# A change to a kernel

A Trainium2 kernel in Tile. Each change is traced through the code before it is run; then its result is given, and at the end why.

## The inputs

From the reference program:

~~~python
D_MODEL = 1024
BATCH = 1
SEQ = 512
DEPTH = 2
N_MIXERS = 2
N_A = (DEPTH + 1) // 2
N_B = DEPTH // 2
D_RNN = D_MODEL
LRU_BLOCKS = 16
LRU_BW = D_RNN // LRU_BLOCKS
LRU_CONV = 4
LRU_C = 8.0
RWKV_N = 64
RWKV_H = D_MODEL // RWKV_N
R_DECAY = 64
R_AAA = 64
R_GATE = 160
GN_EPS = 64e-5
D_FF = 3 * D_MODEL
FFN_CONV = 3
RMS_EPS = 1e-6
kernel_name = 'hybrid_rglru_rwkv7_convffn'
_drawn_inputs = setup_inputs
def setup_inputs(seed: int = 0) -> dict:
    key = jax.random.key(seed)
    ks = iter(jax.random.split(key, 48))
    f32 = jnp.float32
    nrm = lambda shape, scale: jax.random.normal(next(ks), shape, f32) * scale
    uni = lambda shape, lo, hi: jax.random.uniform(next(ks), shape, f32, lo, hi)
    d = D_MODEL
    u_a = uni((N_A, D_RNN), 0.9, 0.999)
    a_init = u_a ** (1.0 / LRU_C)
    return {
        'x': nrm((BATCH, SEQ, d), 1.0),
        'lru_norm': 1.0 + nrm((N_A, d), 0.02),
        'lru_w_in': nrm((N_A, d, 2 * D_RNN), d ** -0.5),
        'lru_b_in': nrm((N_A, 2 * D_RNN), 0.01),
        'lru_conv_w': nrm((N_A, LRU_CONV, D_RNN), LRU_CONV ** -0.5),
        'lru_conv_b': nrm((N_A, D_RNN), 0.01),
        'lru_gate_w': nrm((N_A, 2, LRU_BLOCKS, LRU_BW, LRU_BW), LRU_BW ** -0.5),
        'lru_gate_b': nrm((N_A, 2, LRU_BLOCKS, LRU_BW), 0.01),
        'lru_lambda': jnp.log(a_init) - jnp.log1p(-a_init),
        'lru_w_out': nrm((N_A, D_RNN, d), D_RNN ** -0.5),
        'lru_b_out': nrm((N_A, d), 0.01),
        'rwkv_norm': 1.0 + nrm((N_B, d), 0.02),
        'rwkv_mix': uni((N_B, 6, d), 0.0, 1.0),
        'rwkv_w_rkv': nrm((N_B, 3, d, d), d ** -0.5),
        'rwkv_w0': uni((N_B, d), -5.0, -1.0),
        'rwkv_w1': nrm((N_B, d, R_DECAY), d ** -0.5),
        'rwkv_w2': nrm((N_B, R_DECAY, d), 0.1 * R_DECAY ** -0.5),
        'rwkv_a0': nrm((N_B, d), 0.1),
        'rwkv_a1': nrm((N_B, d, R_AAA), d ** -0.5),
        'rwkv_a2': nrm((N_B, R_AAA, d), 0.1 * R_AAA ** -0.5),
        'rwkv_g1': nrm((N_B, d, R_GATE), d ** -0.5),
        'rwkv_g2': nrm((N_B, R_GATE, d), R_GATE ** -0.5),
        'rwkv_k_k': 0.85 + nrm((N_B, d), 0.05),
        'rwkv_k_a': 1.0 + nrm((N_B, d), 0.05),
        'rwkv_r_k': nrm((N_B, RWKV_H, RWKV_N), 0.1),
        'rwkv_ln_w': 1.0 + nrm((N_B, d), 0.02),
        'rwkv_ln_b': nrm((N_B, d), 0.01),
        'rwkv_w_out': nrm((N_B, d, d), d ** -0.5),
        'ffn_norm': 1.0 + nrm((DEPTH, d), 0.02),
        'ffn_w_up': nrm((DEPTH, d, 2 * D_FF), d ** -0.5),
        'ffn_conv_w': nrm((DEPTH, FFN_CONV, D_FF), FFN_CONV ** -0.5),
        'ffn_conv_b': nrm((DEPTH, D_FF), 0.01),
        'ffn_w_down': nrm((DEPTH, D_FF, d), D_FF ** -0.5),
        'final_norm': 1.0 + nrm((d,), 0.02),
    }
def setup_inputs(seed=0):
    import zlib
    import numpy as np
    out = dict(_drawn_inputs(seed))
    spreads = {}
    factors = {'lru_norm': 3.71,
     'lru_gate_b': 8.0,
     'lru_b_out': 16.467,
     'rwkv_norm': 3.418,
     'rwkv_w1': 8.0,
     'rwkv_w2': 8.0,
     'rwkv_a0': 2.97,
     'rwkv_a1': 3.14,
     'rwkv_a2': 3.123,
     'rwkv_k_k': 3.48,
     'rwkv_ln_w': 50.344,
     'rwkv_ln_b': 64.0,
     'ffn_conv_b': 28.751,
     'final_norm': 8.036,
     'ffn_norm': 8.0}
    for name, (base, spread) in spreads.items():
        noise = np.random.default_rng([zlib.crc32(name.encode()), seed]).standard_normal(out[name].shape)
        drawn = base * np.exp(spread * noise) if base else spread * noise
        out[name] = __import__('jax').numpy.asarray(drawn.astype(out[name].dtype))
    for name, factor in factors.items():
        out[name] = (out[name] * factor).astype(out[name].dtype)
    return out
~~~

## The kernel

This version passes the check below. Parts that the changes do not touch are left out, as marked.

~~~python
from contextlib import ExitStack
import concourse.bass as bass
import concourse.tile as tile
from concourse import mybir
from concourse.masks import make_identity
F32 = mybir.dt.float32
F32R = mybir.dt.float32r
AF = mybir.ActivationFunctionType
ALU = mybir.AluOpType
AX = mybir.AxisListType
PSUM = bass.MemoryType.PSUM
DRAM = bass.MemoryType.DRAM
NOSYNC = mybir.DependencyInfo(mybir.DependencyClass.NoSync, mybir.DependencyReason.DATA)
P = 128
D = 1024
T = 512
KB = D // P
DFF = 3072
FB = DFF // P
C = 64
NC = T // C
EPS = 1e-6
# ... lines 23 to 40 stand in the diff
    def mm3(self, ps, w, x, start, stop, more=False):
        wh, wl = w
        xh, xl = x
        mm = lambda *a, **kw: self.nc.tensor.matmul(ps, *a, skip_group_check=more, **kw)
        mm(wh, xh, start=start, stop=False)
        mm(wh, xl, start=False, stop=False)
        mm(wl, xh, start=False, stop=stop)
    def push(self, task, lane=0):
        self.tasks[lane].append(task)
    def background(self, n, lane=0):
        tasks = self.tasks[lane]
        self.due[lane] += n
        while self.due[lane] >= 1:
            self.due[lane] -= 1
            while tasks and next(tasks[0], None) is None:
                tasks.pop(0)
    def need(self, what):
        while what not in self.done:
            self.background(1)
    def drain(self):
        for lane, tasks in enumerate(self.tasks):
            while tasks:
                self.background(1, lane)
        self.due = [0, 0, 0]
    def bank(self, name="ps"):
        return self.psum.tile([P, 512], F32, tag="bank", name=name, bufs=8)
    def b4(self, dt, shape, name):
        return self.xsp.tile([P] + list(shape), dt, tag="b4", name=name, bufs=N4)
    def pair(self, name):
        t = self.b4(F32R, (2, T), name)
        return t[:, 0], t[:, 1]
    def split(self, src, hi, lo, dve=False, pin=False):
        put = (self.nc.vector.tensor_copy if dve else self.nc.scalar.copy)(hi, src)
        if pin:
            self.tc.keep_in_program_order(put)
        self.nc.vector.tensor_tensor(lo, src, hi.bitcast(F32), ALU.subtract)
    def plan_weights(self):
# ... lines 78 to 85 stand in the diff
            for g in groups:
# ... lines 87 to 93 stand in the diff
                    a = lambda i, j: piece(up, j * 512, (1 - i) * DFF + n * 256, 4)
                    if n in HALVES:
                        for first, more in (((0, 0), None), ((1, 1), (1, 0)), ((0, 1), None), ((1, 0), (0, 0)), ((1, 1), None)):
                            plan.append((a(*first), 4, True, more and a(*more)))
                    else:
                        for i, j in ((1, 0), (0, 0), (1, 1), (0, 1)):
                            plan.append((a(i, j), 4, False, None))
                self.quads.append(len(plan))
            def dd(row, n):
                for g in range(2):
                    for k in range(0, n, 2):
                        add(dn, row + k * P, g * 512)
            gu(0)
            for six in range(1, 6):
                gu(six)
# ... lines 109 to 125 stand in the diff
        self.n_load = self.n_split = self.n_used = 0
    def weights_load(self, upto):
        while self.n_load < min(upto, len(self.plan)):
# ... lines 129 to 135 stand in the diff
            self.n_load += 1
    def weights_split(self, upto, pin=False):
        while self.n_split < min(upto, len(self.plan)):
            i = self.n_split
            if self.plan[i][2]:
                self.n_split += 1
                continue
            self.weights_load(i + 1)
            raw = self.loaded.pop(i)
            k = self.plan[i][1]
            hi = self.b4(F32R, (k, D // k), f"wh{i}")
            lo = self.b4(F32R, (k, D // k), f"wl{i}")
            for j in range(k) if i == 0 else [slice(0, k)]:
                self.split(raw[:, j], hi[:, j], lo[:, j], pin=pin)
            self.splitted[i] = (hi, lo)
            self.n_split += 1
    def next_weights(self, ahead=2):
        while self.plan[self.n_used][2]:
            self.n_used += 1
        i = self.n_used
        self.weights_load(i + 3)
# ... lines 157 to 159 left out
    def project_gen(self, xs, evac, nob=4, kb=8, kc=2, join=2, early=None, x0=0, ahead=2):
        pss = [self.bank(f"acc{o}") for o in range(nob)]
        n = kb // kc
        for cs in [[c] for c in range(n - join)] + [list(range(max(n - join, 0), n))]:
            first = early and cs[0] == 0
            ws = [self.next_weights(1 if first else ahead) for _ in cs]
            if first:
                (wh, wl), = ws
                for o in range(nob):
                    self.mm3(pss[o], (wh[:, 0, o * P : (o + 1) * P], wl[:, 0, o * P : (o + 1) * P]), xs[0], True, False)
                early()
                self.weights_split(2, pin=True)
            for o in range(nob):
                for c, (wh, wl) in zip(cs, ws):
                    for k in range(1 if first else 0, kc):
                        kk = c * kc + k
                        self.mm3(pss[o], (wh[:, k, o * P : (o + 1) * P], wl[:, k, o * P : (o + 1) * P]),
                                 xs[x0 + kk], kk == 0, kk == kb - 1)
                        if k % 2:
# ... lines 179 to 181 left out
                            half = len(cs) == 2 and 2 * o + 2 == nob and k == kc - 1 and c == cs[-1]
                            yield c + 1 if last else c if half else 0
    def project(self, *args, after=None, rate=2, rate1=0, **kw):
        for c in self.project_gen(*args, **kw):
            self.background(rate)
            self.background(rate1, 1)
            if c and after:
                after(c - 1)
    def setup(self):
        self.tasks, self.due, self.done = ([], [], []), [0, 0, 0], set()
        nc, tc, ctx = self.nc, self.tc, self.ctx
        self.const = ctx.enter_context(tc.tile_pool(name="const", bufs=1))
        self.psum = ctx.enter_context(tc.tile_pool(name="psum", bufs=1, space=PSUM))
        self.xsp = ctx.enter_context(tc.tile_pool(name="xsp", bufs=1))
        dram = ctx.enter_context(tc.tile_pool(name="dram", bufs=1, space=DRAM))
        self.xd = dram.tile([P, KB, T], F32, name="xd")
        self.tgd = dram.tile([160, T], F32, name="tgd")
        c = self.const
        self.x = c.tile([P, KB, T], F32, tag="x", name="x", bufs=1)
        c.tile([P, 24], F32, name="pad")
        self.ident = c.tile([P, P], F32, name="ident")
        make_identity(nc, self.ident)
        self.inv_d = c.tile([P, 1], F32, name="inv_d")
        nc.vector.memset(self.inv_d, 1.0 / D)
        self.mhalf = c.tile([P, 1], F32, name="mhalf")
        nc.scalar.mul(self.mhalf, self.inv_d, -0.5 * D)
        self.pv = c.tile([P, 4 * P], F32, name="pv")
        self.col = {}
        for g, group in enumerate(PARAMS):
            r = 0
# ... lines 212 to 242 stand in the diff
        nc.vector.tensor_scalar(self.om, self.vec("rwkv_mix", 0, 48), -1.0, 1.0, ALU.mult, ALU.add)
        nc.vector.tensor_scalar(self.oka, self.vec("rwkv_k_a", 0, 8), -1.0, 1.0, ALU.mult, ALU.add)
        nc.vector.tensor_scalar(self.nkk, self.vec("rwkv_k_k", 0, 8), -1.0, None, ALU.mult)
        yield 1
    def vec(self, name, i, n=1):
        c = self.col[name] + i
# ... lines 249 to 262 stand in the diff
            nc.scalar.activation(self.sqacc, xb, AF.Square)
        else:
            sq = self.xsp.tile([P, T], F32, tag="sq", name="sq", bufs=3)
            nc.scalar.activation(sq, xb, AF.Square)
            nc.vector.tensor_tensor(self.sqacc, self.sqacc, sq, ALU.add)
    def norm_end(self, rbs):
        nc = self.nc
        ps = self.bank("ssq")
        for b in range(4):
            nc.tensor.matmul(ps[:, b : b + 1], self.sqacc[:, b * P : (b + 1) * P], self.inv_d, start=True, stop=True)
        ms = self.xsp.tile([P, 4], F32, tag="ms", name="ms", bufs=2)
        nc.vector.tensor_scalar(ms, ps[:, :4], EPS, None, ALU.add)
        yield from self.inverse_root(ms, rbs)
    def inverse_root(self, ms, rbs):
        nc = self.nc
        rs = self.rs = self.xsp.tile([P, 4], F32, tag="rs", name="rs", bufs=2)
        nc.gpsimd.tensor_tensor(rs, ms, self.mhalf.to_broadcast([P, 4]), ALU.pow)
        yield 1
        pb = self.bank("rbc")
        for b in range(4):
            nc.tensor.matmul(pb[:, b * P : (b + 1) * P], rs[:, b : b + 1].to_broadcast([P, P]), self.ident, start=True, stop=True)
        rb = self.xsp.tile([P, T], F32, tag="sq", name="rb", bufs=3)
        nc.scalar.copy(rb, pb)
        rbs.append(rb)
# ... lines 287 to 343 stand in the diff
            gl = pool.tile([P, 8, P], F32R, name="gl")
            nsp, sp, hsp, cb2, nb, gbi = (pool.tile([P, 8], F32, name=n) for n in ("nsp8", "sp8", "hsp8", "cb2", "nb", "gbi"))
            half = lambda e: slice(e * 64, e * 64 + 64)
            inorder = {}
            def behind(name, ins):
                if name in inorder:
                    tc.add_manual_dep(ins.ins, inorder[name].ins.name, NOSYNC, reason="tables")
                return ins
            def gate_weights():
                lam = self.vec("lru_lambda", 0, 8)
                y, s, s2 = (pool.tile([P, 8], F32, name=n) for n in ("spy", "sps", "sps2"))
                nc.scalar.activation(y, lam, AF.Abs)
                nc.scalar.activation(y, y, AF.Exp, scale=-1.0)
                nc.vector.tensor_scalar(s, y, 2.0, None, ALU.add)
                nc.vector.reciprocal(s, s)
                nc.vector.tensor_tensor(s, s, y, ALU.mult)
                nc.vector.tensor_tensor(s2, s, s, ALU.mult)
                nc.vector.tensor_scalar(sp, s2, 1.0 / 17, None, ALU.mult)
                yield 1
                for j in range(7, 0, -1):
                    nc.vector.scalar_tensor_tensor(sp, sp, 1.0 / (2 * j + 1), s2, ALU.add, ALU.mult)
                nc.vector.tensor_scalar(sp, sp, 1.0, None, ALU.add)
                yield 1
                nc.vector.tensor_tensor(sp, sp, s, ALU.mult)
                nc.vector.tensor_scalar(sp, sp, 16.0, None, ALU.mult)
                nc.vector.tensor_scalar(s, lam, -8.0, 0.0, ALU.mult, ALU.max)
                nc.vector.tensor_tensor(sp, sp, s, ALU.add)
                nc.vector.tensor_scalar(nsp, sp, -1.0, None, ALU.mult)
                nc.vector.tensor_scalar(hsp, sp, 0.5, None, ALU.mult)
                bu = self.vec("lru_b_in", 8, 8)
                nc.vector.tensor_tensor(cb2, self.vec("lru_conv_w", 0, 8), self.vec("lru_conv_w", 8, 8), ALU.add)
                for j in range(2, 4):
                    nc.vector.tensor_tensor(cb2, cb2, self.vec("lru_conv_w", 8 * j, 8), ALU.add)
                nc.vector.tensor_tensor(cb2, cb2, bu, ALU.mult)
                nc.vector.tensor_tensor(cb2, cb2, self.vec("lru_conv_b", 0, 8), ALU.add)
                nc.vector.tensor_scalar(nb, bu, -1.0, None, ALU.mult)
                yield 1
                for e in range(2):
# ... lines 382 to 410 stand in the diff
                nc.vector.tensor_tensor(u[:, 3:], ps, rbs[0], ALU.mult)
            def gates(b):
                u = us.pop(b)
                xr = t("xr", 3)
                cw = lambda j: self.vec("lru_conv_w", j * 8 + b)
                nc.vector.tensor_scalar(xr, u[:, 0:T], cw(0), cb2[:, b : b + 1], ALU.mult, ALU.add)
# ... lines 417 to 424 left out
                for j, (w, x) in enumerate(((gh, xh), (gh, xl), (gl, xh))):
                    for e in range(2):
                        nc.tensor.matmul(ps[e], w[half(e), b, :], x[half(e)], start=j == 0, stop=j == 2, tile_position=(e * 64, 0))
                yield 1
                r, i, th = t("r", 6), t("i", 9), t("th", 6)
                for e in range(2):
                    h, o = half(e), half(1 - e)
                    behind("exp", nc.scalar.activation(r[h], ps[e][h], AF.Sigmoid, bias=self.vec("lru_gate_b", b)[h]))
                    behind("exp", nc.scalar.activation(i[h], ps[e][o], AF.Sigmoid, bias=gbi[o, b : b + 1]))
                yield 1
                inorder["th"] = behind("exp", nc.scalar.activation(th, r, AF.Tanh, scale=hsp[:, b : b + 1]))
                nc.vector.tensor_tensor(i, i, xr, ALU.mult)
                st[b] = (r, i, th)
                yield 1
            def recur(bs):
                for b in bs:
                    inorder["sqrt"] = behind("th", nc.scalar.activation(st[b][2], st[b][2], AF.Sqrt))
                    nc.vector.tensor_tensor(st[b][1], st[b][1], st[b][2], ALU.mult)
                    yield 1
                for b in bs:
                    r, i, th = st[b]
                    last = behind("sqrt", nc.scalar.activation(r, r, AF.Exp, scale=nsp[:, b : b + 1]))
# ... lines 447 to 452 left out
            def branch(b, ps):
                yn[b] = t("yn", 4)
                nc.vector.tensor_tensor(yn[b], ps, rbs[0], ALU.mult)
            def gated(bs):
                for b in bs:
                    behind("exp", nc.scalar.activation(yn[b], yn[b], AF.Gelu_apprx_tanh, bias=self.vec("lru_b_in", b)))
                    yield 1
                for b in bs:
                    hs = st[b][1]
                    nc.vector.tensor_tensor(hs, hs, yn[b], ALU.mult)
                    if b % 2:
                        oh, ol = self.pair("out")
                    else:
                        ox = pool.tile([P, 2, T], F32R, tag="out", name="out", bufs=4)
                        oh, ol = ox[:, 0], ox[:, 1]
                    self.split(hs, oh, ol)
                    outs[b] = (oh, ol)
# ... lines 470 to 476 stand in the diff
            self.push(recur(range(4)))
            for b in (6, 7):
                self.push(gates(b))
            self.push(recur(range(4, 8)))
            for g in range(2):
                self.project(xs, lambda o, ps: branch(g * 4 + o, ps), rate=1.9)
                self.push(gated(range(g * 4, g * 4 + 4)))
            xs2 = {}
            self.norm_begin()
            def fin(b, ps):
                xb = self.x[:, b, :]
                nc.vector.scalar_tensor_tensor(xb, ps, self.vec("lru_b_out", b), xb, ALU.add, ALU.add)
                xs2[b] = self.norm_block(b, self.vec("ffn_norm", b))
            for g in range(2):
                self.project(outs, lambda o, ps: fin(g * 4 + o, ps), rate=1.7)
        return xs2
    def ffn(self, l, xs, finish, after=None):
        nc, tc = self.nc, self.tc
        last = l == 1
        with tc.tile_pool(name=f"ffn{l}", bufs=1) as pool:
            def t(tag, bufs, dt=F32, n=T):
                return pool.tile([P, n], dt, tag=tag, name=tag, bufs=bufs)
            rbs, norm = [], []
# ... lines 500 to 504 left out
            if last:
                xtok = pool.tile([P, 4, D], F32, name="xtok")
            def by_tokens():
                for b in range(4):
                    for h in range(2):
                        ps = self.bank("xtk")
                        for j in range(4):
                            nc.tensor.transpose(ps[:, j * P : (j + 1) * P], self.x[:, h * 4 + j, b * P : (b + 1) * P], self.ident)
                        nc.scalar.copy(xtok[:, b, h * 512 : (h + 1) * 512], ps)
                        yield 1
            def start(c):
                if c == 0:
                    norm.append(self.norm_end(rbs))
                    next(norm[0])
                elif c == 1:
                    next(norm[0])
                    if last:
                        self.push(by_tokens())
# ... lines 523 to 525 left out
            gain = lambda b: self.vec("ffn_norm", l * 8 + b)
            def operands():
                n1, t2, t3, t4 = sums
                def parts(t, k, f):
                    nc.scalar.copy(t[:, 0, k], f)
                    nc.vector.tensor_tensor(t[:, 1, k], f, t[:, 0, k].bitcast(F32), ALU.subtract)
                stt = nc.vector.scalar_tensor_tensor
                minus = pool.tile([P, 4], F32, name="minus")
                nc.vector.tensor_scalar(minus, self.vec("ffn_norm", l * 8 + 4, 4), -1.0, None, ALU.mult)
                for k in range(4):
                    x1, x2 = self.x[:, k, :], self.x[:, 4 + k, :]
                    d, f = two(t("s", 7)), two(t("s", 7))
                    nc.scalar.mul(d[:, 0], x1[:, H:], gain(k))
                    stt(d[:, 1], x1[:, 0:H], gain(k), d[:, 0], ALU.mult, ALU.subtract)
                    parts(n1, k, d[:, 1])
                    stt(f[:, 0], x2[:, H:], minus[:, k : k + 1], d[:, 1], ALU.mult, ALU.subtract)
                    parts(t2, k, f[:, 0])
                    stt(f[:, 1], x2[:, 0:H], minus[:, k : k + 1], f[:, 0], ALU.mult, ALU.subtract)
                    parts(t4, k, f[:, 1])
                    stt(d[:, 1], x2[:, H:], gain(4 + k), d[:, 0], ALU.mult, ALU.subtract)
                    parts(t3, k, d[:, 1])
                op = {i: [tuple(part[:, h] for part in xs[k + k0][:2]) for k in range(4)]
# ... lines 548 to 552 left out
            def hidden(n):
                if last and n // 2 % 2:
                    if n == 2:
                        self.drain()
# ... lines 557 to 564 left out
            class Pair:
# ... lines 566 to 578 left out
                def room(pair):
                    pair.hid = hidden(pair.n)
                    hids.extend((pair.hid[:, e, 0], pair.hid[:, e, 1]) for e in range(2))
            class Whole(Pair):
                order = (("G0", "U0", "G1", "U1"), ())
                def weights(pair, p):
# ... lines 585 to 607 left out
            class Halves(Pair):
                order = ((1, 5, 6, 2, 7), (3, 4))
                def weights(pair, p):
# ... lines 611 to 677 left out
            def products(upto, more=2):
                while True:
# ... lines 680 to 683 left out
                    if p == "G0" and n + 1 in HALVES:
                        self.weights_load(quads[n + 1] + 4)
# ... lines 686 to 693 left out
            def down(n, b0, blocks, between, then):
                final = n == 11
                pieces = blocks // 2
                for g in range(2):
                    if last:
                        pss = [self.bank(f"acc{o}") for o in range(4)]
                        end = final and g == 1
                        for cs in [range(pieces)] if g else [(i,) for i in range(pieces)]:
# ... lines 702 to 704 left out
                            for b in range(4):
                                s = slice(b * P, (b + 1) * P)
                                for m in (slice(0, 256), slice(256, 512)) if end and b == 3 else (slice(0, 512),):
# ... lines 708 to 715 left out
                                    if cs[-1] == pieces - 1:
# ... lines 717 to 724 left out
                    else:
                        def ev(o, ps):
# ... lines 727 to 729 left out
                            if final:
                                finish(b, room)
                        def hook(c):
                            if not g and c == 0:
                                between()
                            elif not g and c == pieces - 1:
                                then()
                        self.project(hids, ev, kb=blocks, join=2 if g else 1, rate=0.5 if final else 2, after=hook, x0=b0)
            rooms = []
            def room(b):
                if b % 2 == 0:
                    rooms.append(pool.tile([P, 2, 2, T], F32R, tag="xt", name="hx", bufs=4))
                return rooms[-1][:, b % 2, 0], rooms[-1][:, b % 2, 1]
            for n in range(3, 12, 2):
                products((n, 7))
                if n == 11 and not last:
                    self.norm_begin()
                    self.push(self.lora_weights())
                down(n, 2 * n - 6, 4 if n < 11 else 8, lambda: products((n, 4)), lambda: ahead(at[0] + 2))
            if not last:
                after()
# ... lines 751 to 765 stand in the diff
            t = self.b4(F32, (KB, P), "lt")
            scaled(t[:, :, 0:64], wa[:, :, 0:64], v, 3, 64)
            scaled(t[:, :, 64:128], wa[:, :, 64:128], v, 4, 64)
            yield 1
            hi, lo = self.b4(F32R, (KB, P), key), self.b4(F32R, (KB, P), key)
            self.split(t, hi, lo)
# ... lines 772 to 778 stand in the diff
        s = self.b4(F32R, (KB, 2, 64), "g2")
        self.split(t, s[:, :, 0], s[:, :, 1])
        self.lora["g2"] = s
        yield 1
        for key, v in (("g0", self.om), ("g1", mix)):
            t = self.b4(F32, (KB, P), "lt")
            scaled(t, g, v, 5, P)
            yield 1
            hi, lo = self.b4(F32R, (KB, P), key), self.b4(F32R, (KB, P), key)
            self.split(t, hi, lo)
            self.lora[key] = (hi, lo)
            yield 1
    def rwkv(self):
        nc, tc = self.nc, self.tc
        x = self.x
        with tc.tile_pool(name="rbig", bufs=1) as big:
            big.tile([P, 32], F32, name="pad")
            PC = big.tile([P, KB, NC], F32, name="PC")
            selk = big.tile([P, KB, 32], F32, name="selk")
            early = [big.tile([P, 2, 2, T], F32R, tag=f"LT{i}", name=f"early{i}", bufs=1) for i in range(2)]
            again = lambda name, *shape, dt=F32: big.tile([P] + list(shape), dt, tag=name, name=name, bufs=1)
            self.LT, self.big = lambda i: again(f"LT{i}", 32, C), big
            with tc.tile_pool(name="rl", bufs=1) as pool:
# ... lines 802 to 804 left out
            with tc.tile_pool(name="rk", bufs=1) as pool:
                mv = self.rwkv_krv(pool, mk, mr, AR, BK, PC, selk, LTs)
            with tc.tile_pool(name="rch", bufs=1) as pool:
                return self.rwkv_chunks(pool, mv, AR, BK, PC, selk, LTs, again)
    def mix(self, i, cb, at=None, late=False, dve=(False, False)):
        nc, h = self.nc, self.x
        mt = self.xsp.tile([P, T], F32, tag="sq", name="mt", bufs=3)
        v = self.om[:, i * 8 + cb : i * 8 + cb + 1]
        if dve[0]:
            nc.vector.tensor_scalar(mt, h[:, cb, :], v, None, ALU.mult)
        else:
            m = nc.scalar.mul(mt, h[:, cb, :], v)
            if late:
                self.tc.keep_in_program_order(m)
        nc.vector.scalar_tensor_tensor(mt[:, 1:], h[:, cb, : T - 1], self.vec("rwkv_mix", i * 8 + cb), mt[:, 1:], ALU.mult, ALU.add)
        hi, lo = at or self.pair("mix")
        self.split(mt, hi, lo, dve[1])
        return hi, lo
    def mixes(self, i, out):
        for cb in range(len(out), KB):
            out.append(self.mix(i, cb, late=True, dve=(False, True) if i == 0 else (True, False)))
# ... lines 826 to 835 left out
    def rwkv_lora(self, xs):
        nc = self.nc
        self.drain()
        L = self.lora
        w = lambda key, cb: (L[key][0][:, cb, :], L[key][1][:, cb, :])
        ps = {}
        self.mk, rbs = [], []
        norm = self.norm_end(rbs)
        def first(*keys):
            for key in keys:
                ps[key] = self.bank("l" + key)
            for cb in range(KB):
                for key in keys:
# ... lines 849 to 860 left out
                nc.vector.scalar_tensor_tensor(self.x[:, cb, :], self.x[:, cb, :], self.vec("rwkv_norm", cb), rbs[0], ALU.mult, ALU.mult)
# ... lines 862 to 868 left out
        self.first = ps, rb
    def rwkv_lora_k(self, pool, AR, BK, early):
        nc, I = self.nc, self.I
        (ps, rb), mk = self.first, self.mk
        def shifted(cur, old, name):
            f = pool.tile([P, T], F32, tag="lf", name=name, bufs=2)
            g = pool.tile([P, T + 1], F32, tag="lo", name=name, bufs=1)
# ... lines 876 to 887 left out
        nc.vector.scalar_tensor_tensor(self.x[:, 7, :], self.x[:, 7, :], self.vec("rwkv_norm", 7), rb, ALU.mult, ALU.mult)
# ... lines 889 to 895 left out
            f3 = pool.tile([P, T + 1], F32, tag="lo", name="lf3", bufs=1)[0:32]
# ... lines 897 to 905 left out
        def second():
# ... lines 907 to 911 left out
            for name in ("w2", "a2"):
                raw = self.b4(F32, (D,), "l2raw")
# ... lines 914 to 945 left out
        self.drain()
        return mk, mr
    def rwkv_krv(self, pool, mk, mr, AR, BK, PC, selk, LTs):
# ... lines 949 to 962 left out
                nc.gpsimd.tensor_copy(selk[hb, b, e : e + 1], self.vec("rwkv_r_k", b)[hb])
# ... lines 964 to 974 left out
        def prepare(g):
            ssq = self.bank("ssq")
            sqs = []
            for j in range(4):
# ... lines 979 to 984 left out
                sq, pinv, fac, kp = two[:, j % 2], t("pinv", 2), t("fac", 1), t("kp", 1)
# ... lines 986 to 996 left out
                nc.vector.scalar_tensor_tensor(a, a, self.vec("rwkv_k_k", b), bytok(kp), ALU.mult, ALU.mult)
# ... lines 998 to 1010 left out
            pv = pt.rearrange("p (c j w) -> p c j w", c=4, w=32)[:, :, :, 0:2]
# ... lines 1012 to 1067 left out
    def solve(self, H, AR, BK, LTs):
        nc = self.nc
        half = lambda i: slice(i * 64, i * 64 + 64)
# ... lines 1071 to 1079 left out
        for c in range(0, 4, 2):
# ... lines 1081 to 1089 left out
            for h in range(2):
                pv = pvs[h]
# ... lines 1092 to 1101 left out
        X = self.b4(F32, (32, 32), "X")
# ... lines 1103 to 1123 left out
        lo = [slice(q * 64, q * 64 + 32) for q in range(2)]
        hi = [slice(q * 64 + 32, q * 64 + 64) for q in range(2)]
        bank = lambda name: self.bank(name).rearrange("p (u s) -> p u s", s=32)
        for g in range(2):
            us = slice(g * 16, g * 16 + 16)
# ... lines 1129 to 1136 left out
        for g in range(2):
            us = slice(g * 16, g * 16 + 16)
# ... lines 1139 to 1146 left out
    def rwkv_chunks(self, pool, mv, AR, BK, PC, selk, LTs, again):
        nc, tc, I = self.nc, self.tc, self.I
        V = self.x.rearrange("p k t -> p (k t)").rearrange("p (c n) -> p c n", c=4)
        half = lambda i: slice(i * 64, i * 64 + 64)
# ... lines 1151 to 1176 left out
        def groups(n):
# ... lines 1178 to 1227 left out
        def step(n, between):
# ... lines 1229 to 1235 left out
            flat = lambda t: t.rearrange("p i h t -> p i (h t)")
# ... lines 1237 to 1291 left out
        def tail(H, c2):
            y = ytok[H, c2].rearrange("p b (h i) -> p (b h) i", h=2)
            wide = lambda ap: ap.unsqueeze(2).to_broadcast([P, 8, C])
            sm = lambda name: self.xsp.tile([P, 8, C], F32, tag="sq", name=name, bufs=3)
# ... lines 1296 to 1299 left out
            sq = sm("ysq")
# ... lines 1301 to 1338 left out
            bt = self.xsp.tile([P, T], F32, tag="sq", name="bt", bufs=3)
# ... lines 1340 to 1347 left out
        def gate_weights():
            tg, tg2, w, w2 = (self.b4(F32, (n,), "g2raw") for n in (T, T, D, D))
            nc.sync.dma_start(tg, self.tgd[0:P, :])
            nc.sync.dma_start(w, I["rwkv_g2"][0, 0:P])
            for e in range(3):
                r = slice(e * 32, e * 32 + 32)
                nc.sync.dma_start(tg2[r], self.tgd[P:160, :])
                nc.sync.dma_start(w2[r], I["rwkv_g2"][0, P:160])
            for _ in range(6):
                yield 1
            tgs = self.pair("tgs")
            self.split(tg, *tgs)
            yield 1
            ts, ws = self.b4(F32R, (T,), "tgs2")[0:96], self.b4(F32R, (D,), "g2s")[0:96]
            for t, raw, r in ((ts, tg2, slice(32, 64)), (ws, w2, slice(64, 96))):
                nc.scalar.copy(t, raw[0:96])
                nc.vector.tensor_tensor(t[r], raw[r], t[r].bitcast(F32), ALU.subtract)
            yield 1
            wp = self.b4(F32R, (D,), "g2h"), self.b4(F32R, (D,), "g2l")
            self.split(w, *wp)
            g2.extend([tgs, ts, wp, ws])
            yield 1
# ... lines 1370 to 1377 left out
            yb = self.xsp.tile([P, T], F32, tag="sq", name="yg", bufs=3)
# ... lines 1379 to 1383 left out
        def first_half():
# ... lines 1385 to 1388 left out
            xs = [ys[b] for b in range(4)]
# ... lines 1390 to 1421 left out
        for n in range(N + 1):
            while n == NC - 1 and self.tasks[1]:
                self.background(1, 1)
            if n == NC:
                self.drain()
# ... lines 1427 to 1429 left out
            step(n, trail)
            m = n - 1
            if m > 0 and m % 2:
                tails.append(tail(m // NC, m % NC // 2))
                next(tails[-1])
            if n == NC + 1:
                self.push(first_half(), 1)
        trail()
        gp = [gate_mm(b) for b in range(4, 8)]
        self.background(3, 1)
        trail()
        self.background(1, 1)
        gate_mul(4, gp[0])
        self.drain()
        for i in range(1, 4):
            gate_mul(4 + i, gp[i])
        self.norm_begin()
        xs = {}
        def fin(b, ps):
            nc.vector.tensor_tensor(self.x[:, b, :], xr[:, b, :], ps, ALU.add)
            xs[b] = self.norm_block(b, self.vec("ffn_norm", 8 + b))
        yb = [ys[4 + b] for b in range(4)]
        for g in range(4):
            self.project(yb, lambda o, ps: fin(g * 2 + o, ps), 2, 4, 4)
        return xs
    def run(self):
# ... lines 1456 to 1458 left out
        xs = self.lru()
        hs = []
        def spill(b, room):
            nc.sync.dma_start(self.xd[:, b, :], self.x[:, b, :])
            hs.append(self.norm_block(b, self.vec("rwkv_norm", b), room(b)))
        self.ffn(0, xs, spill, lambda: self.rwkv_lora(hs))
        xs = self.rwkv()
        fgs = []
        def finish(b, n, xt, pool):
            if not fgs:
                fgs.append(pool.tile([P, 2, D], F32, tag="xt", name="fg", bufs=4)[:, 0])
                nc.gpsimd.dma_start(fgs[0], self.I["final_norm"].unsqueeze(0).to_broadcast([P, D]))
                fgs.append(pool.tile([P, 4, 6], F32, name="fss"))
            fg, ss = fgs[0], fgs[1][:, b]
            part = {0: 0, 512: 1, 768: 2}[n.start]
            end = n.stop == D
            sq = self.xsp.tile([P, T], F32, tag="sq", name="fsq", bufs=3)
            nc.scalar.activation(sq[:, 0 : n.stop - n.start], xt[:, n], AF.Square, scale=D**-0.5, accum_out=ss[:, part : part + 1])
            if part == 0:
                nc.vector.tensor_scalar(ss[:, 3:4], ss[:, 0:1], EPS, None, ALU.add)
# ... lines 1479 to 1486 left out
            for i in range(2):
# ... lines 1488 to 1490 left out
                elif i:
                    nc.vector.tensor_scalar(xt[:, c], xt[:, c], ss[:, 4:5], None, ALU.mult)
                else:
                    nc.scalar.mul(xt[:, c], xt[:, c], ss[:, 4:5])
                (nc.sync if i else nc.scalar).dma_start(self.out[0, b * P : (b + 1) * P, c], xt[:, c])
        self.ffn(1, xs, finish)
# ... lines 1497 to 1514 stand in the diff
    with tile.TileContext(nc) as tc:
        hybrid_kernel(tc, aps, out)
    r = _run(nc, [arrays], core_ids=[0])
    return r.results[0]["out_0_dram"]
~~~

## The check

Each version is built for the chip and then run in the instruction-level simulator with its race detector on. The run must end, and the outputs must be finite and agree with the reference within bounds. A version can fail by a data race, a semaphore race, a deadlock, NaN or inf, wrong values, a read of memory that it has not written, or a refusal by the build. The simulator fills memory that was never written with NaN and refuses most reads of bytes that still belong to an earlier tile. Tile gives a tile its slot at its first write; tiles of one tag take their slots in the order in which the code first writes them, while other ready work may be reordered; a deadlock over slots is found when the kernel is built. The race detector takes semaphore waits and drains, with what follows from them, as order. Queue order serves between TensorE's matmuls and transposes, except in the row-tile case below; on another engine it does not order a compute instruction's write after an earlier compute instruction's read, whatever the distance. It also counts as data races, when nothing orders them, two engines on one PSUM bank and 32-partition quadrant, reads included; two matmuls from different row tiles of one tiling mode into one bank and quadrant; and two Pool instructions in which different Q7 cores both read or both write the same 16 partitions, the cores being counted from each operand's start partition. A wait on an engine's compute instruction covers its earlier compute instructions. Most reads of SBUF or PSUM bytes last written under another tensor's name are refused, padding included.

## Change 1, to the kernel above

~~~diff
--- before.py
+++ after.py
@@ -23,18 +23,40 @@
 GN_EPS = 64e-5
 DECAY_C = 0.6065306597126334
 N4 = 21
-WARM2 = 20
-WARM = 14
+WARM = 19
 HALVES = (3, 5, 7, 9, 11)
 PARAMS = [
     [("lru_b_in", 16), ("lru_conv_w", 32), ("lru_conv_b", 8),
      ("lru_gate_b", 16), ("lru_lambda", 8), ("lru_b_out", 8),
-     ("rwkv_norm", 8), ("rwkv_w0", 8), ("rwkv_a0", 8), ("rwkv_k_k", 8)],
+     ("rwkv_norm", 8), ("rwkv_w0", 8), ("rwkv_a0", 8), ("rwkv_k_k", 8), ("lru_norm", 8)],
     [("rwkv_mix", 48), ("rwkv_k_a", 8), ("rwkv_r_k", 8), ("rwkv_ln_w", 8),
      ("rwkv_ln_b", 8), ("ffn_norm", 16)],
     [("ffn_conv_w0", 72), ("ffn_conv_b0", 24)],
     [("ffn_conv_w1", 72), ("ffn_conv_b1", 24)],
 ]
+def pieces():
+    def full(name, lead, groups):
+        for g in groups:
+            for k in range(0, 8, 2):
+                yield name, lead, k * P, g * 512, 2
+    yield from full("lru_w_in", (0,), [2, 3, 0, 1])
+    yield from full("lru_w_out", (0,), [0, 1])
+    for i in (1, 0):
+        yield from full("rwkv_w_rkv", (0, i), [0, 1])
+    for g in range(4):
+        for k in range(0, 8, 4):
+            yield "rwkv_w_rkv", (0, 2), k * P, g * 256, 4
+    for h in range(2):
+        for g in range(4):
+            yield "rwkv_w_out", (0,), h * 512, g * 256, 4
+    for l in range(2):
+        for n in range(12):
+            for j in range(2):
+                for i in range(2):
+                    yield "ffn_w_up", (l,), j * 512, (1 - i) * DFF + n * 256, 4
+        for k in range(0, FB, 2):
+            for g in range(2):
+                yield "ffn_w_down", (l,), k * P, g * 512, 2
 class Kernel:
     def __init__(self, ctx, tc, I, out):
         self.ctx, self.tc, self.nc, self.I, self.out = ctx, tc, tc.nc, I, out
@@ -78,8 +100,9 @@
         I = self.I
         plan = []
         self.quads = []
+        index = {key: i for i, key in enumerate(pieces())}
         def piece(w, r0, c0, k):
-            return w[r0 : r0 + k * P, c0 : c0 + D // k].rearrange("(k p) c -> p k c", p=P)
+            return I["weights"][index[w + (r0, c0, k)]].rearrange("p (k c) -> p k c", k=k)
         def add(w, r0, c0, k=2):
             plan.append((piece(w, r0, c0, k), k, False, None))
         def full(w, groups, rows=8):
@@ -87,7 +110,7 @@
                 for k in range(0, rows, 2):
                     add(w, k * P, g * 512)
         def ffn(l):
-            up, dn = I["ffn_w_up"][l], I["ffn_w_down"][l]
+            up, dn = ("ffn_w_up", (l,)), ("ffn_w_down", (l,))
             def gu(six):
                 for n in range(2 * six, 2 * six + 2):
                     self.quads.append(len(plan))
@@ -109,17 +132,17 @@
                 if six < 5:
                     dd((six - 1) * 512, 4)
             dd(2048, 8)
-        full(I["lru_w_in"][0], [2, 3, 0, 1])
-        full(I["lru_w_out"][0], [0, 1])
+        full(("lru_w_in", (0,)), [2, 3, 0, 1])
+        full(("lru_w_out", (0,)), [0, 1])
         ffn(0)
         for i in (1, 0):
-            full(I["rwkv_w_rkv"][0, i], [0, 1])
+            full(("rwkv_w_rkv", (0, i)), [0, 1])
         for g in range(4):
             for k in range(0, 8, 4):
-                add(I["rwkv_w_rkv"][0, 2], k * P, g * 256, 4)
+                add(("rwkv_w_rkv", (0, 2)), k * P, g * 256, 4)
         for h in range(2):
             for g in range(4):
-                add(I["rwkv_w_out"][0], h * 512, g * 256, 4)
+                add(("rwkv_w_out", (0,)), h * 512, g * 256, 4)
         ffn(1)
         self.plan = plan
         self.loaded, self.splitted = {}, {}
@@ -129,7 +152,13 @@
             i = self.n_load
             src, k, _, more = self.plan[i]
             raw = self.b4(F32, (k, D // k), f"raw{i}")
-            self.nc.sync.dma_start(raw, src)
+            if i:
+                self.nc.sync.dma_start(raw, src)
+            else:
+                for j in range(k):
+                    self.nc.sync.dma_start(raw[:, j], src[:, j])
+                    if j == 0:
+                        self.nc.sync.dma_start(self.pv[:, 0:P], self.I["params"][:, 0:P])
             if more is not None:
                 self.nc.gpsimd.dma_start(raw, more, accum_op=ALU.add)
             self.loaded[i] = raw
@@ -212,31 +241,8 @@
             for name, n in group:
                 self.col[name] = g * P + r
                 r += n
-    def load_params(self):
-        nc, I = self.nc, self.I
-        raw = self.xsp.tile([P, 4, P], F32, tag="sq", name="pvraw", bufs=3)
-        nc.vector.memset(raw, 0.0)
-        for g, group in enumerate(PARAMS):
-            r = 0
-            for name, n in group:
-                if name.startswith("ffn_conv"):
-                    src = I[name[:-1]][int(name[-1])]
-                else:
-                    src = I[name]
-                dims = " ".join("abcde"[: len(src.shape)])
-                flat = src.rearrange(f"{dims} -> ({dims})") if len(src.shape) > 1 else src
-                nc.gpsimd.dma_start(raw[r : r + n, g, :], flat.rearrange("(r p) -> r p", p=P))
-                r += n
-        self.pvraw = raw
-    def params_group(self, g):
-        ps = self.bank("pvps")
-        self.nc.tensor.transpose(ps[:, :P], self.pvraw[:, g, :], self.ident)
-        self.nc.vector.tensor_copy(self.pv[:, g * P : (g + 1) * P], ps[:, :P])
     def params_rest(self):
         nc = self.nc
-        for g in range(1, 4):
-            self.params_group(g)
-            yield 1
         self.om = self.const.tile([P, 48], F32, name="om")
         self.oka = self.const.tile([P, 8], F32, name="oka")
         self.nkk = self.const.tile([P, 8], F32, name="nkk")
@@ -249,14 +255,17 @@
         return self.pv[:, c : c + n]
     def norm_begin(self):
         self.sqacc = self.xsp.tile([P, T], F32, tag="sq", name="sqacc", bufs=3)
-    def norm_block(self, cb, gain, room=None):
+    def scaled_block(self, cb, gain, room=None):
         nc = self.nc
         xb = self.x[:, cb, :]
         hi, lo = room or self.pair(f"xs{cb}")
         nc.scalar.mul(hi, xb, gain)
         nc.vector.scalar_tensor_tensor(lo, xb, gain, hi.bitcast(F32), ALU.mult, ALU.subtract)
+        return hi, lo
+    def norm_block(self, cb, gain, room=None):
+        x = self.scaled_block(cb, gain, room)
         self.squares(cb)
-        return hi, lo
+        return x
     def squares(self, cb):
         nc, xb = self.nc, self.x[:, cb, :]
         if cb == 0:
@@ -287,57 +296,37 @@
         yield 1
     def load_x(self):
         nc = self.nc
-        x = self.I["x"][0].rearrange("(b p) d -> p b d", p=P)
-        xin = [self.b4(F32, (4, 256), f"xin{i}") for i in range(4)]
-        ln = self.const.tile([P, 8], F32, name="ln")
-        lnr = self.xsp.tile([P, T], F32, tag="sq", name="lnr", bufs=3)[0:8, 0:P]
-        nc.sync.dma_start(lnr, self.I["lru_norm"].rearrange("a (r p) -> (a r) p", p=P))
-        for i in range(4):
-            if i == 0:
-                nc.sync.dma_start(xin[0][:, :, 0:P], x[:, :, 0:P])
-                self.weights_load(1)
-                nc.sync.dma_start(xin[0][:, :, P:], x[:, :, P : 2 * P])
-                continue
-            nc.sync.dma_start(xin[i], x[:, :, i * 256 : (i + 1) * 256])
-            if i < 3:
-                self.weights_load(i + 1)
-        self.load_params()
+        xT = self.I["xT"]
+        nc.scalar.dma_start(self.x[:, 0], xT[:, 0])
+        self.weights_load(1)
+        nc.sync.dma_start(self.x[:, 1], xT[:, 1])
+        for i in range(1, 4):
+            self.weights_load(i + 1)
+            nc.sync.dma_start(self.x[:, 2 * i : 2 * i + 2], xT[:, 2 * i : 2 * i + 2])
+        nc.sync.dma_start(self.pv[:, P:], self.I["params"][:, P:])
         ps = self.bank("warm")
-        def warm(n):
-            for i in range(n):
-                nc.tensor.transpose(ps[:, i % 4 * P : i % 4 * P + P], self.ident, self.ident)
-        warm(WARM)
-        ps = self.bank("lnps")
-        nc.tensor.transpose(ps[:, :8], lnr, self.ident[0:8, 0:8])
-        nc.vector.tensor_copy(ln, ps[:, :8])
-        self.ssq = self.const.tile([P, 4, 4], F32, name="ssq4")
+        for i in range(WARM):
+            nc.tensor.transpose(ps[:, i % 4 * P : i % 4 * P + P], self.ident, self.ident)
+        self.norm_begin()
         xs = []
         def block(cb):
-            ps = self.bank("xT")
-            for b in range(4):
-                nc.tensor.transpose(ps[:, b * P : (b + 1) * P], xin[cb // 2][:, b, cb % 2 * P : cb % 2 * P + P], self.ident)
-            hi, lo = self.pair(f"xs{cb}")
-            nc.scalar.mul(hi, ps, ln[:, cb : cb + 1])
-            nc.vector.scalar_tensor_tensor(lo, ps, ln[:, cb : cb + 1], hi.bitcast(F32), ALU.mult, ALU.subtract)
-            xs.append((hi, lo))
-            (nc.scalar.copy if cb < 4 else nc.vector.tensor_copy)(self.x[:, cb, :], ps)
-        def squares(i):
-            for b in range(4):
-                sq = self.xsp.tile([P, 256], F32, tag="sq", name="sqin", bufs=3)
-                self.tc.keep_in_program_order(nc.scalar.activation(sq, xin[i][:, b, :], AF.Square, accum_out=self.ssq[:, b, i : i + 1]))
-        return xs, block, squares, warm
+            xs.append(self.scaled_block(cb, self.vec("lru_norm", cb)))
+        return xs, block
     def lru(self):
         nc, tc, I = self.nc, self.tc, self.I
-        xs, block, squares, warm = self.load_x()
+        xs, block = self.load_x()
         with tc.tile_pool(name="lru", bufs=1) as pool:
             def t(tag, bufs, dt=F32, n=T):
                 return pool.tile([P, n], dt, tag=tag, name=tag, bufs=bufs)
             block(0)
             self.weights_split(1)
-            warm(WARM2)
             def blocks():
                 for cb in range(2, KB):
                     block(cb)
+                    self.squares(cb - 2)
+                    yield 1
+                for cb in range(KB - 2, KB):
+                    self.squares(cb)
                     yield 1
             pool.tile([P, 56], F32, name="pad")
             gh = pool.tile([P, 8, P], F32R, name="gh")
@@ -382,29 +371,26 @@
                     nc.scalar.copy(gbi[half(1 - e)], self.vec("lru_gate_b", 8, 8)[half(e)])
                 yield from self.params_rest()
                 graw = self.b4(F32, (8, P), "graw")
-                for g in range(2):
-                    for e in range(2):
-                        src = I["lru_gate_w"][0, g].rearrange("(b e) c d -> e c b d", e=2)[e]
-                        nc.sync.dma_start(graw[half(e), :, half(g ^ e)], src)
+                nc.sync.dma_start(graw, I["gates"])
                 yield 1
                 yield 1
                 self.split(graw, gh, gl)
                 yield 1
-            st, us, rbs, root = {}, {}, [], []
+            st, us, rbs = {}, {}, []
+            def scale():
+                root = self.norm_end(rbs)
+                for step in (0, 1, 0, 0, 1):
+                    if step:
+                        next(root)
+                    yield 1
             def first(c):
-                if c < 2:
-                    squares(2 * c)
-                    squares(2 * c + 1)
-                    if c == 1:
-                        self.params_group(0)
-                        self.push(gate_weights())
-                        ms = self.xsp.tile([P, 4], F32, tag="ms", name="ms", bufs=2)
-                        nc.vector.tensor_reduce(ms, self.ssq, AX.X, ALU.add)
-                        nc.vector.tensor_scalar(ms, ms, 1.0 / D, EPS, ALU.mult, ALU.add)
-                        root.append(self.inverse_root(ms, rbs))
-                        next(root[0])
+                if c == 1:
+                    self.drain()
+                    self.push(scale(), 1)
+                    self.push(gate_weights())
                 elif c == 2:
-                    next(root[0])
+                    while not rbs:
+                        self.background(1, 1)
             def take(b, ps):
                 u = us[b] = t("u", 4, n=T + 3)
                 nc.vector.tensor_copy(u[:, 0:3], nb[:, b : b + 1].to_broadcast([P, 3]))
@@ -470,7 +456,7 @@
                     yield 1
             self.push(blocks())
             for g in range(2):
-                self.project(xs, lambda o, ps: take(g * 4 + o, ps), after=None if g else first, rate=1.2, join=2 if g else 1,
+                self.project(xs, lambda o, ps: take(g * 4 + o, ps), after=None if g else first, rate=1.2, rate1=0 if g else 1.2, join=2 if g else 1,
                              early=None if g else lambda: block(1))
                 for b in (0, 1, 2, 3) if g == 0 else (4, 5):
                     self.push(gates(b))
@@ -751,15 +737,12 @@
     def lora_weights(self):
         nc, I = self.nc, self.I
         self.lora = {}
-        def rows(name):
-            return I[name][0].rearrange("(k p) c -> p k c", p=P)
         def scaled(t, raw, vec, i, n):
             v = vec[:, i * 8 : i * 8 + 8].unsqueeze(2).to_broadcast([P, KB, n])
             nc.vector.tensor_tensor(t, raw, v, ALU.mult)
         wa, gg2 = self.b4(F32, (KB, P), "waraw"), self.b4(F32, (KB, 32), "g2raw")
-        nc.sync.dma_start(wa[:, :, 0:64], rows("rwkv_w1"))
-        nc.sync.dma_start(wa[:, :, 64:128], rows("rwkv_a1"))
-        nc.sync.dma_start(gg2, rows("rwkv_g1")[:, :, P:160])
+        nc.sync.dma_start(wa, I["lora"][:, :, 0:P])
+        nc.sync.dma_start(gg2, I["lora"][:, :, 2 * P :])
         yield 1
         mix = self.vec("rwkv_mix", 0, 48)
         for key, v in (("wa0", self.om), ("wa1", mix)):
@@ -772,7 +755,7 @@
             self.lora[key] = (hi, lo)
             yield 1
         g = self.b4(F32, (KB, P), "graw")
-        nc.sync.dma_start(g, rows("rwkv_g1")[:, :, 0:P])
+        nc.sync.dma_start(g, I["lora"][:, :, P : 2 * P])
         t = self.b4(F32, (KB, 64), "lt")
         scaled(t[:, :, 0:32], gg2, self.om, 5, 32)
         scaled(t[:, :, 32:64], gg2, mix, 5, 32)
@@ -1497,18 +1480,39 @@
 def hybrid_kernel(tc, I, out):
     with ExitStack() as ctx:
         Kernel(ctx, tc, I, out).run()
-_INS = ["x", "lru_norm", "lru_w_in", "lru_b_in", "lru_conv_w", "lru_conv_b", "lru_gate_w", "lru_gate_b", "lru_lambda",
-        "lru_w_out", "lru_b_out", "rwkv_norm", "rwkv_mix", "rwkv_w_rkv", "rwkv_w0", "rwkv_w1", "rwkv_w2", "rwkv_a0",
-        "rwkv_a1", "rwkv_a2", "rwkv_g1", "rwkv_g2", "rwkv_k_k", "rwkv_k_a", "rwkv_r_k", "rwkv_ln_w", "rwkv_ln_b",
-        "rwkv_w_out", "ffn_norm", "ffn_w_up", "ffn_conv_w", "ffn_conv_b", "ffn_w_down", "final_norm"]
+_INS = ["rwkv_w2", "rwkv_a2", "rwkv_g2", "rwkv_ln_w", "final_norm"]
+def layouts(inputs):
+    import numpy as np
+    a = {name: np.asarray(inputs[name]) for name in inputs}
+    columns = np.zeros((4, P, P), np.float32)
+    for g, group in enumerate(PARAMS):
+        r = 0
+        for name, n in group:
+            src = a[name[:-1]][int(name[-1])] if name.startswith("ffn_conv") else a[name]
+            columns[g, r : r + n] = src.reshape(n, P)
+            r += n
+    rows = lambda w: w.reshape(-1, P, w.shape[-1]).transpose(1, 0, 2)
+    gates = np.zeros((2, 64, 8, 2, 64), np.float32)
+    for g in range(2):
+        w = a["lru_gate_w"][0, g].reshape(8, 2, 64, 64)
+        for e in range(2):
+            gates[e, :, :, g ^ e] = w[:, e].transpose(1, 0, 2)
+    return {
+        "xT": rows(a["x"][0].T),
+        "params": columns.transpose(2, 0, 1).reshape(P, 4 * P),
+        "gates": gates.reshape(P, 8, P),
+        "lora": rows(np.concatenate([a["rwkv_w1"][0], a["rwkv_a1"][0], a["rwkv_g1"][0]], axis=1)),
+        "weights": np.stack([rows(a[name][lead][r0 : r0 + k * P, c0 : c0 + D // k]).reshape(P, D) for name, lead, r0, c0, k in pieces()]),
+        **{name: a[name] for name in _INS},
+    }
 def kernel(**inputs):
     import numpy as _np
     import concourse.bacc as _bacc
     from concourse.bass_utils import run_bass_kernel_spmd as _run
     nc = _bacc.Bacc("TRN2", target_bir_lowering=False, num_devices=1)
     arrays, aps = {}, {}
-    for name in _INS:
-        a = _np.ascontiguousarray(inputs[name])
+    for name, a in layouts(inputs).items():
+        a = _np.ascontiguousarray(a)
         arrays[f"in_{name}_dram"] = a
         aps[name] = nc.dram_tensor(f"in_{name}_dram", a.shape, mybir.dt.from_np(a.dtype), kind="ExternalInput").ap()
     out = nc.dram_tensor("out_0_dram", (1, T, D), F32, kind="ExternalOutput").ap()
~~~

### Trace

1. Hunks in order.
 - Constants: `WARM2` goes, `WARM = 19`; `("lru_norm", 8)` joins group 0; a generator `pieces()` is added.
 - `plan_weights`: `piece` reads `I["weights"][index[...]]`; matrices become `(name, lead)` keys.
 - `weights_load`: piece 0 is loaded per `j`, with a DMA into `pv[:, 0:P]` between.
 - `load_params`, `params_group` and three steps of `params_rest` go.
 - `norm_block` is divided into `scaled_block` and `squares`.
 - `load_x`: `self.x` filled by DMA from `xT`; `xin`, `ln`, `lnr`, `ssq4`, `pvraw` and the `xT` and `lnps` banks go.
 - `lru`: `blocks()` calls `squares`; `scale()` runs on lane 1; `gates` is one DMA; `rate1=1.2` for g=0.
 - `lora_weights` reads `I["lora"]`; `layouts` builds the arrays on the host.

2. Does every plan key exist in `pieces()`? `w + (r0, c0, k)` on `("lru_w_in", (0,))` gives `("lru_w_in", (0,), k*P, g*512, 2)`, which is the yielded tuple. `rwkv_w_rkv` has leads `(0, 1)` and `(0, 0)` with k=2, then `(0, 2)` with k=4 and columns g*256; both sides agree. For `ffn_w_up`, `a(i, j)` asks for `j*512, (1-i)*DFF + n*256, 4`; n runs 0 to 11 and i, j over 0 and 1, all yielded. `ffn_w_down` asks `row + k*P` with row (six-1)*512 or 2048 and k even: multiples of 256 up to 2816, the range of `range(0, FB, 2)`. No KeyError follows.

3. Does the packed layout match? `rows` turns a [256, 512] slice into [2,128,512], then [128,2,512], then [128,1024]. `rearrange("p (k c) -> p k c", k=k)` gives element (p,k,c) = row k*128+p, as the old view did. For k=4 it is [128,4,256]. The accumulating `more` source has the same shape as `raw`. The values agree.

4. Parameters. Group 0 sums to 16+32+8+16+8+8+8+8+8+8 = 120, plus 8 = 128, which just fits P. `columns[g, r:r+n]` is [n,128]; `transpose(2,0,1).reshape(P, 512)` puts row r of group g in column g*128+r, equal to `self.col`. `ffn_conv_w0` is [3,3072] as 72 rows. `rwkv_r_k` has 1024 values, 8 rows. Unused rows are zeros and are transferred too, so no byte of `pv` stays unwritten.

5. Who writes `pv` before its first read? `weights_load(1)` in `load_x` issues `dma_start(self.pv[:, 0:P], ...)` for i=0; `pv[:, P:]` follows in `load_x`. `block(0)` in `lru` comes later and reads column 120. `params_rest` reads the later columns from a task pushed later still. These are tracked tile accesses, so the reader waits for the DMA's full count. The suspicion of an unwritten read ends here.

6. `xT`: `x[0].T` is [1024,512], so `rows` gives [128,8,512]. `self.x[:, 0]` and `[:, 1]` are loaded singly; i=1..3 load blocks 2-3, 4-5, 6-7. All eight are covered. DMA goes to SBUF, not PSUM, from ACT and SP queues, both legal HWDGE issuers.

7. `scaled_block`: ScalarE writes `hi` in F32R from SBUF. VectorE reads `xb` and `hi.bitcast(F32)`, both starting at partition 0, with a `[P,1]` scalar, also at partition 0. The Trainium skill's VectorE page ties its hang to two SBUF inputs starting in different quadrants; here they share one.

8. Are `xs` ready in time? With join=1, chunks are [0],[1],[2],[3]. Chunk 0 uses `xs[0]`, then `early()` appends `xs[1]`. Its four steps give 4.8 background credits: blocks 2,3,4,5. Chunk 1 needs 2,3 and brings the total to 9.6, more than the eight yields of `blocks()` (six blocks plus two squares-only steps). `first(1)` then calls `drain()`, so even with fewer credits blocks 6 and 7 and all squares are in before `scale()`.

9. Is `rbs` filled before `take`? `drain` resets dues to 0. Steps (0,1,0,0,1): chunk 2 gives 4.8 credits on lane 1, four steps, the second running `norm_end` to the pow. `first(2)` loops `background(1, 1)`: due 1.8, fifth step, which resumes past the pow and appends `rb`. The loop ends. `take` evacuates in chunk 3, later.

10. `take` also reads `nb`, written in the third segment of `gate_weights`, pushed at `first(1)`. Chunk 2 runs four lane 0 steps from due 0. Three suffice, so `nb` and `cb2` are written in program order before `take(0)`. `gates(b)` is queued behind `gate_weights` on the same lane, so `gh`, `gl` and `gbi` precede it.

11. Slots of tag `sq` (3): `sqacc`, whose first write is `squares(0)`, then `sq` for blocks 1 to 7, each released after its add, then `rb`. At most sqacc plus two others; no wait on a later tile appears. `pvraw` and `lnr` no longer hold slots. In `b4` (21): eight `xs` pairs, about four raws, about six hi/lo and `graw` come to 19, and the four `xin` are gone.

12. PSUM: the `warm` bank receives TensorE transposes only and is never read. Four `acc` banks, `ssq` and `rbc` come to six of eight. `ssq` columns are single start/stop matmuls, so a cleared bit loses nothing that accumulates.

13. Mean square: `sqacc` sums eight blocks per partition; the matmul with `inv_d` = 1/1024 sums the partitions, and EPS is added in `norm_end`. This equals the old tensor_reduce result up to rounding.

14. `gates`: `w[:, e]` is [b,c,d], transposed to [c,b,d] in slot `g ^ e`, matching `graw[half(e), :, half(g ^ e)]`; the whole tile is covered. `lora`: 64+64+160 = 288 columns; 0:128 is w1 and a1, 128:256 is g1[:, :128], and 256: is 32 wide like `gg2`. Both agree.

15. Remaining inputs: printed uses of `I` are `rwkv_g2`, `final_norm`, `weights`, `params`, `gates`, `lora`, `xT`, and `w2`/`a2` by name; all are supplied. `rwkv_ln_w` serves lines left out. The local `pieces = blocks // 2` in `down` does not hide the global used in `plan_weights`. Removed pool DMAs and transposes leave no reader: `ssq4`, `pvraw` and `ln` are named in no printed line.

16. Weighing: no fault was found. The riskiest new access is `take` reading `rbs[0]`, closed by `while not rbs: self.background(1, 1)`. The version is expected to pass, with residual doubt from lines left out.

Verdict before the run: it passes the check (chance of passing: 88 in 100).

### Result

The version passed the check.

## Why change 1 passed

A near version read memory that it had not written, or went out of bounds:

~~~text
RuntimeError: Attempt to read data for sbuf tensor nb_136 (id: 25) accessed memory that's uninitialized
~~~

From that version to this one:

~~~diff
--- before.py
+++ after.py
@@ -387,9 +387,9 @@
                 if c == 1:
                     self.drain()
-                    self.push(scale())
+                    self.push(scale(), 1)
                     self.push(gate_weights())
                 elif c == 2:
                     while not rbs:
-                        self.background(1)
+                        self.background(1, 1)
             def take(b, ps):
                 u = us[b] = t("u", 4, n=T + 3)
@@ -457,5 +457,5 @@
             self.push(blocks())
             for g in range(2):
-                self.project(xs, lambda o, ps: take(g * 4 + o, ps), after=None if g else first, rate=1.2, join=2 if g else 1,
+                self.project(xs, lambda o, ps: take(g * 4 + o, ps), after=None if g else first, rate=1.2, rate1=0 if g else 1.2, join=2 if g else 1,
                              early=None if g else lambda: block(1))
                 for b in (0, 1, 2, 3) if g == 0 else (4, 5):
~~~

The easiest place to break is `take`, which reads `nb` and `rbs[0]` in the last chunk of g=0, while background tasks write both. `nb` is written before the third `yield 1` of `gate_weights`.

In the near version `self.push(scale())` put `scale` ahead of `gate_weights` on lane 0. After `self.drain()` the dues are 0. Chunk 2 offers four calls at 1.2, so four steps, all taken by `scale`. `while not rbs: self.background(1)` spends one more, the fifth, which appends `rb`. `gate_weights` has then had no step. One further call would give at most two of the three it needs. So `take(0)` read an unwritten `nb`, the tensor that the message names.

In this version `self.push(scale(), 1)` and `rate1=0 if g else 1.2` give `scale` its own lane. The same four lane 0 calls now give `gate_weights` four steps, and three reach `nb`. On lane 1 `scale` gets its four, and `self.background(1, 1)` gives the fifth.

The rule comes from the code, in `background`: a lane's steps go to its first unfinished task. The message confirms that an unwritten read is refused. The evacuation line itself is left out. A chip run is not run.

The trace in hindsight. The forecast was right. Step 10 decided it: four lane 0 steps from due 0, three of which reach `nb`. Step 9 recounts correctly too, with the fifth lane 1 step filling `rbs`.

Step 16 named `rbs[0]` as the riskiest access. The near version also had a `while not rbs` loop and fell on `nb`, which only step 10 closes; the trace did not see that the lane choice is what protects it.

Steps 8 to 10 rest on four yields per chunk, partly in left-out lines. Step 11's 19 slots use two "about" counts, and step 15 guesses at left-out uses of `rwkv_ln_w`. The pass settles the keys, layouts and slots as far as the check exercises them.

To carry over. When new work is pushed ahead of a generator on a paced task lane, count the steps left before the first reader of each tile which that generator writes; a loop that forces one result does not force the others.
